# A change to a kernel

A Trainium2 kernel in raw Bass. Each change is traced through the code before it is run; then its result is given, and at the end why.

## The inputs

From the reference program:

~~~python
D_MODEL = 1024
BATCH = 1
SEQ = 1024
DEPTH = 2
DEC_BATCH = 8
DEC_SEQ = 8
PAST_LEN = 1024
PAGE_SIZE = 128
N_MIXERS = 2
N_A_LAYERS = (DEPTH + 1) // 2
N_B_LAYERS = DEPTH // 2
P_DIM = 256
EPS = 1e-6
ROPE_THETA = 10000.0
CHUNK = 128
A_WIDTH = 2 * D_MODEL
A_GROUPS = 8
A_GROUP_DIM = A_WIDTH // A_GROUPS
N_HEADS = 8
HEAD_DIM = D_MODEL // N_HEADS
N_KV_HEADS = 2
B_WIDTH = N_HEADS * HEAD_DIM
KV_WIDTH = N_KV_HEADS * HEAD_DIM
IDX_HEADS = 8
IDX_DIM = 64
TOPK_MAX = 256
Q_BLOCK = 128
B_SPLITS = (B_WIDTH, KV_WIDTH, KV_WIDTH, IDX_HEADS * IDX_DIM, IDX_DIM, IDX_HEADS, B_WIDTH)
B_IN = sum(B_SPLITS)
kernel_name = 'hybrid_gmlp_dsa_decode_step'
_drawn_inputs = setup_inputs
def setup_inputs(seed: int = 0) -> dict:
    key = jax.random.key(seed)
    ks = jax.random.split(key, 24)
    n_pages = PAST_LEN // PAGE_SIZE
    n_pool = (DEC_BATCH * n_pages * 5) // 4
    nrm = lambda k, shape, scale=1.0: jax.random.normal(k, shape, jnp.float32) * scale
    page_table = jax.random.permutation(ks[5], n_pool)[:DEC_BATCH * n_pages].reshape(DEC_BATCH, n_pages).astype(jnp.int32)
    return {
        'x_prompt': nrm(ks[0], (BATCH, SEQ, D_MODEL)),
        'x_sample': nrm(ks[1], (DEC_BATCH, DEC_SEQ, D_MODEL)),
        'cache_k': nrm(ks[2], (n_pool, N_B_LAYERS, PAGE_SIZE, N_KV_HEADS, HEAD_DIM)),
        'cache_v': nrm(ks[3], (n_pool, N_B_LAYERS, PAGE_SIZE, N_KV_HEADS, HEAD_DIM)),
        'cache_ik': nrm(ks[4], (n_pool, N_B_LAYERS, PAGE_SIZE, IDX_DIM)),
        'page_table': page_table,
        'p_prompt': nrm(ks[6], (DEPTH, BATCH, SEQ, P_DIM)),
        'p_sample': nrm(ks[7], (DEPTH, DEC_BATCH, DEC_SEQ, P_DIM)),
        'g_norm': 1.0 + nrm(ks[8], (DEPTH, D_MODEL), 0.05),
        'w_in_a': nrm(ks[9], (N_A_LAYERS, D_MODEL, 3 * A_WIDTH), D_MODEL ** -0.5),
        'w_s_a': nrm(ks[10], (N_A_LAYERS, A_GROUPS, CHUNK, CHUNK), CHUNK ** -0.5),
        'b_s_a': 1.0 + nrm(ks[11], (N_A_LAYERS, A_GROUPS, CHUNK), 0.1),
        'g_v_a': 1.0 + nrm(ks[12], (N_A_LAYERS, A_WIDTH), 0.05),
        'w_out_a': nrm(ks[13], (N_A_LAYERS, A_WIDTH, D_MODEL), A_WIDTH ** -0.5),
        'w_in_b': nrm(ks[14], (N_B_LAYERS, D_MODEL, B_IN), D_MODEL ** -0.5),
        'g_q_b': 1.0 + nrm(ks[15], (N_B_LAYERS, HEAD_DIM), 0.05),
        'g_k_b': 1.0 + nrm(ks[16], (N_B_LAYERS, HEAD_DIM), 0.05),
        'g_ik_b': 1.0 + nrm(ks[17], (N_B_LAYERS, IDX_DIM), 0.05),
        'w_out_b': nrm(ks[18], (N_B_LAYERS, B_WIDTH, D_MODEL), B_WIDTH ** -0.5),
        'g_pe': 1.0 + nrm(ks[19], (DEPTH, D_MODEL), 0.05),
        'w_pe_gate': nrm(ks[20], (DEPTH, D_MODEL, D_MODEL), D_MODEL ** -0.5),
        'w_pe_proj': nrm(ks[21], (DEPTH, P_DIM, D_MODEL), P_DIM ** -0.5),
    }
def setup_inputs(seed=0):
    import zlib
    import numpy as np
    out = dict(_drawn_inputs(seed))
    spreads = {}
    factors = {'g_q_b': 8.0, 'g_pe': 5.063}
    for name, (base, spread) in spreads.items():
        noise = np.random.default_rng([zlib.crc32(name.encode()), seed]).standard_normal(out[name].shape)
        drawn = base * np.exp(spread * noise) if base else spread * noise
        out[name] = __import__('jax').numpy.asarray(drawn.astype(out[name].dtype))
    for name, factor in factors.items():
        out[name] = (out[name] * factor).astype(out[name].dtype)
    return out
~~~

## The kernel

This version passes the check below. Parts that the changes do not touch are left out, as marked.

~~~python
from contextlib import ExitStack
import numpy as np
import concourse.bass as bass
from concourse import mybir
F32 = mybir.dt.float32
F32R = mybir.dt.float32r
BF16 = mybir.dt.bfloat16
I32 = mybir.dt.int32
U32 = mybir.dt.uint32
ALU = mybir.AluOpType
ACT = mybir.ActivationFunctionType
AX = mybir.AxisListType
P = 128
D = 1024
KD = D // P
SEQ, DEC_B, DEC_T = 1024, 8, 8
NS = DEC_B * DEC_T
NT = NS + SEQ
TP = NT + 4
NC3 = TP // 3
CHUNK = 128
NBLK = SEQ // CHUNK
# ... lines 23 to 30 left out
NH, DH, NKV, REP = 8, 128, 2, 4
IH, ID = 8, 64
# ... lines 33 to 37 left out
BANK = 512
GROUPS = [(0, 576, 4, True), (576, 516, 4, False)]
# ... lines 40 to 57 left out
        self.sems, self.before = sems, before
    def __getitem__(self, name):
        return self.sems[name]
    def at(self, name, value):
        return self.before[name] + value
class Tally:
    def __init__(self, eng, sem):
        self.eng, self.sem, self.n, self.i, self.per = eng, sem, 0, 0, 0
    def link(self, instruction):
        instruction.then_inc(self.sem, 1)
        self.n += 1
        self.eng.wait_ge(self.sem, self.i * self.per + self.n)
    def enter(self, i, per):
        self.i, self.per, self.at = i, per, self.n
    def leave(self, trips):
        assert self.n - self.at == self.per, (self.n - self.at, self.per)
        self.n = self.at + self.per * trips
        self.i = self.per = 0
def hybrid_trunk(nc, x_prompt, x_sample, cache_k, cache_v, cache_ik, page_table, p_prompt, p_sample,
# ... lines 77 to 81 left out
    with ctx:
        def sem(name):
            return ctx.enter_context(nc.semaphore(name))
        at = [(nc.sbuf_base + 63) // 64 * 64]
# ... lines 86 to 99 left out
        ident = fixed("ident", [P, P])
# ... lines 101 to 113 left out
        rbc = fixed("rbc", [P, TP])
# ... lines 115 to 118 left out
        D0, END = at[0], nc.sbuf_usable_end
# ... lines 120 to 147 left out
        H1 = D0 + 2 * KD * TP * 4
# ... lines 149 to 162 left out
        qT = pl("qT", [P, NH, TP])
        sc = pl("sc", [P, block_off(NBLK)])
        scs = pl("scs", [NS, SLS])
        swp = pl("swp", [P, TP])
        tq = pl("tq", [P, TP])
        sqt = pl("sqt", [P, TP])
# ... lines 169 to 176 left out
        pl = region(H1, H1 + NH * TP * 4)
        iqT = pl("iqT", [P, IH // 2, TP])
        csI, snI = pl("csI", [P, TP]), pl("snI", [P, TP])
        ikT = pl("ikT", [P, TP])
        iwT = nc.alloc_sbuf_tensor_at("iwT", [IH, TP], F32, offset=H1 + NH * TP * 4)
        pl = region(X0, X0 + KD * TP * 4)
# ... lines 183 to 189 left out
        pl = region(X0, X0 + KD * TP * 4)
        kT = pl("kT", [P, NKV, TP])
        vtok = pl("vtok", [P, 9, NKV * DH])
        csQ, snQ = pl("csQ", [P, TP]), pl("snQ", [P, TP])
        qb = pl("qb", [P, DEC_B, NKV, NS])
        kout = nc.alloc_sbuf_tensor_at("kout", [P, 9, NKV * DH], F32, offset=H1 + (IH // 2) * TP * 4)
        pl = region(D0, H1)
# ... lines 197 to 200 left out
        Ps = pl("Ps", [NS, SLS])
        PsT = pl("PsT", [P, 9, NS])
        amx, anb, asm, ars = (pl(n, [P, NBLK * NH]) for n in ("amx", "anb", "asm", "ars"))
        smx, snb, ssm, srs, qcol, nqcol = (pl(n, [NS, DEC_B]) for n in ("smx", "snb", "ssm", "srs", "qcol", "nqcol"))
        d8 = pl("d8", [NS, DEC_T])
# ... lines 206 to 213 stand in the diff
        def slot3(s):
            return PS[:, 3 * s:3 * s + 3, 0:NC3]
        def as3(ap):
            return ap.rearrange("p (b n) -> p b n", b=3)
        w_raw = [sem("w_raw0"), sem("w_raw1")]
        w_hi, w_lo = sem("w_hi"), sem("w_lo")
        w_used = sem("w_used")
        cst, cst_dma = sem("cst"), sem("cst_dma")
        dv, av, gv_ = sem("dv"), sem("av"), sem("gp_own")
        x_in = [sem(f"x_in{s}") for s in range(3)]
        x_tr, x_sq, x_ev, x_eva, x_dg = (sem(n) for n in ("x_tr", "x_sq", "x_ev", "x_eva", "x_dg"))
        ws_in, ws_tr, ws_ev, bd_in, gvb_in = (sem(n) for n in
                                                     ("ws_in", "ws_tr", "ws_ev", "bd_in", "gvb_in"))
        norm = {n: sem(f"norm_{n}") for n in ("sum", "rt", "hf", "hi", "lo")}
        turns = [Turn(norm, {n: (0, 2, 4, 7, 10)[t] if n in ("sum", "rt") else KD * t for n in norm})
                 for t in range(5)]
        nA, nG, nB = turns[0:2], [turns[2], turns[4]], turns[3]
        gmlp = {n: sem(f"A_{n}") for n in ("vev", "vtr", "vst", "vsq", "rv", "vs", "mix", "mt", "sz", "ut",
                                           "y", "yhi", "ylo", "xup")}
        sA = [Turn(gmlp, {n: g * {"vsq": 5, "rv": 1, "xup": KD}.get(n, KA) for n in gmlp}) for g in range(2)]
        vo_ok, vo_st = sem("vo_ok"), sem("vo_st")
        embed_sems = {n: sem(f"G_{n}") for n in ("pin", "pein", "ptr", "phi", "plo", "wph", "wpl", "pe", "sig",
# ... lines 236 to 238 left out
        stat = sem("stat")
        xs_out, xs_in, tabI, tabQ, pt_in = (sem(n) for n in ("xs_out", "xs_in", "tabI", "tabQ", "pt_in"))
        iq = {n: sem(f"iq_{n}") for n in ("swa", "t1d", "add")}
        qq = {n: sem(f"qq_{n}") for n in ("swa", "t1d", "add", "st", "end", "rt")}
        kk_ = {n: sem(f"k_{n}") for n in ("swa", "t1d", "sum", "rt", "done", "vev", "st")}
        tt_tr, tt_ev = sem("tt_tr"), sem("tt_ev")
        iw_tr, iw_ev = sem("iw_tr"), sem("iw_ev")
        sc_mm, sc_re, sc_ad, sc_ok = sem("sc_mm"), sem("sc_re"), sem("sc_ad"), sem("sc_ok")
# ... lines 247 to 253 stand in the diff
        kvp = [sem("kvp0"), sem("kvp1")]
        oy = {n: sem(f"oy_{n}") for n in ("y", "hi", "lo", "xup")}
        oy_turn = Turn(oy, {"lo": 0})
        xs = nc.dram_tensor("xs", [P, KD * TP], F32).ap()
        zs = nc.dram_tensor("zs", [KD, P, TP], F32).ap()
        tab = {n: nc.inline_tensor(a, name=n).ap() for n, a in
               zip(("tcI", "tsI", "tcQ", "tsQ"), rope_tables(ID // 2, 2) + rope_tables(DH // 2, 1))}
        STEPS = [(b, h) for b in range(NBLK) for h in range(NH)]
        PIECES = [(n, b, h, m) for n, (b, h) in enumerate(STEPS) for m in range((b + 4) // 4)]
        FIRST = [next(i for i, x in enumerate(PIECES) if x[0] == n) for n in range(len(STEPS))] + [len(PIECES)]
        SCORES = [(b, c, h) for b in range(2, NBLK) for c in range((b + 4) // 4) for h in range(IH)]
        y_tr, y_ev = sem("y_tr"), sem("y_ev")
        y_st = [sem("y_st0"), sem("y_st1")]
# ... lines 267 to 286 left out
        def norm_pe(pe, s, cols):
            for c, (a, n) in enumerate(cols):
                if c >= 2:
                    pe.wait_ge(s["rt"], s.at("rt", c - 1))
                nc.tensor.matmul(PS[:, 6 + c % 2, 0:n], ones[:], acc[:, a:a + n],
                                 start=True, stop=True).then_inc(s["sum"], 1)
        def norm_act(act, s, cols, hi):
            for c, (a, n) in enumerate(cols):
                act.wait_ge(s["sum"], s.at("sum", c + 1))
                nc.scalar.activation(rbc[:, a:a + n], PS[:, 6 + c % 2, 0:n], ACT.Sqrt,
                                     bias=eps[:], scale=1.0 / D).then_inc(s["rt"], 1)
# ... lines 298 to 301 left out
        def norm_dve(dve, own, s, cols, g, hf, hi, lo):
            a, n = cols[0][0], sum(c[1] for c in cols)
            dve.wait_ge(s["rt"], s.at("rt", len(cols)))
            own.link(nc.vector.reciprocal(rbc[:, a:a + n], rbc[:, a:a + n]))
            for k in range(KD + 1):
                if k < KD:
                    if k >= 2:
                        dve.wait_ge(s["lo"], s.at("lo", k - 1))
                    nc.vector.scalar_tensor_tensor(hf(k), xT[:, k, a:a + n], g(k), rbc[:, a:a + n],
                                                   ALU.mult, ALU.mult).then_inc(s["hf"], 1)
# ... lines 312 to 316 left out
        def group_cols(g):
            c0, n, _, _ = GROUPS[g]
# ... lines 319 to 321 left out
        def _(sp):
# ... lines 323 to 351 left out
            def gate_loads(layer):
# ... lines 353 to 355 left out
                sp.wait_ge(nG[layer]["sum"], nG[layer].at("sum", 3))
# ... lines 357 to 366 left out
            sp.wait_ge(nB["sum"], nB.at("sum", 3))
# ... lines 368 to 371 left out
            sp.wait_ge(nB["hf"], nB.at("hf", KD))
# ... lines 373 to 377 left out
            for b in range(DEC_B):
                if b >= 2:
                    sp.wait_ge(ss_["tr"], b - 1)
# ... lines 381 to 400 left out
            for base, off in ((U_Q, 0), (U_Z, ZOFF)):
                with sp.Fori(1 if base == U_Q else 0, NH // 2) as i:
                    for ff in range(2):
                        unit((base + ff) % 2, base + 2 * i + ff, pair(w_in_b[0], off, i, ff))
            for ff in range(2):
# ... lines 406 to 411 stand in the diff
                    page = sp.value_load(ptab[0:1, b * NPAGE + g:b * NPAGE + g + 1],
                                         min_val=0, max_val=cache_k.shape[0] - 1)
                    for dst, src in ((kpg, cache_k), (vpg, cache_v)):
                        sp.dma_start(dst[b % 2][:, g, :],
# ... lines 416 to 427 stand in the diff
            gate_loads(1)
            sp.wait_ge(kk_["st"], 16 * 6)
        @block.gpsimd
        def _(pool):
            own = Tally(pool, gv_)
# ... lines 433 to 435 left out
            nc.gpsimd.memset(xT[:, :, NT:TP], 0.0).then_inc(cst, 1)
            nc.gpsimd.memset(ss[:], 1.0).then_inc(cst, 1)
            nc.gpsimd.memset(sv[:], 1.0).then_inc(cst, 1)
            own.link(nc.gpsimd.memset(ident[:], 0.0))
            nc.gpsimd.affine_select(out=ident[:], in_=ident[:], compare_op=ALU.not_equal, fill=1.0, base=0,
# ... lines 441 to 467 left out
            for g in range(2):
                c0, n, _, _ = GROUPS[g]
# ... lines 470 to 473 left out
                pool.wait_ge(nA[g]["sum"], nA[g].at("sum", 2))
# ... lines 475 to 485 left out
            def gate_pool(layer, last):
                s, base = sG[layer], U_GATE[layer]
                pool.wait_ge(nG[layer]["sum"], nG[layer].at("sum", 3))
                own.link(nc.gpsimd.memset(acc[:], 0.0))
                nc.gpsimd.memset(pThi[:, :, NT:TP].bitcast(F32), 0.0).then_inc(s["plo"], 1)
                nc.gpsimd.memset(pTlo[:, :, NT:TP].bitcast(F32), 0.0).then_inc(s["plo"], 1)
# ... lines 492 to 504 left out
                else:
# ... lines 506 to 509 left out
                    own.leave(KD // 2)
# ... lines 511 to 519 left out
            nc.gpsimd.memset(iqb[:], 0.0).then_inc(ss_["pre"], 1)
            nscore = 0
            for b in range(2, NBLK):
                nscore += IH * ((b + 4) // 4)
                pool.wait_ge(sc_ad, nscore)
                d = slice(block_off(b) + b * P, block_off(b) + (b + 1) * P)
# ... lines 526 to 532 left out
                                    in_=new.rearrange("p (b t) -> p b t", t=DEC_T), compare_op=ALU.is_ge,
                                    fill=MASKED, base=DEC_T - 1, pattern=[[DEC_T, DEC_B], [0, DEC_T]],
                                    channel_multiplier=-1).then_inc(ss_["ok"], 1)
            for u in range(U_K + 1, U_Q + 1):
                split_lo(pool, u % 2, u)
            for base in (U_Q, U_Z):
# ... lines 539 to 545 stand in the diff
                for ff in range(2):
                    split_lo(pool, (U_O + ff + 1) % 2, U_O + 2 * i + ff + 1)
                    pool.wait_ge(oy["xup"], 2 * i + ff + 3)
                    add_squares(sqt[:], bass.ds(2 * i + ff, 1), 0, TP)
            own.leave(KD // 2)
            pool.sem_inc(stat, 1)
            gate_pool(1, True)
        @block.scalar
        def _(act):
# ... lines 555 to 560 left out
            act.sem_inc(z_ev, 2)
            act.wait_ge(cst, 7)
            for j in range(9):
# ... lines 564 to 570 left out
                nc.scalar.activation(xT[:, 4:8, c0:c0 + n],
                                     PSF[:, (2 * (j % 3) + 1) * BANK:(2 * (j % 3) + 2) * BANK]
# ... lines 573 to 578 left out
            for g in range(2):
# ... lines 580 to 600 left out
                nc.scalar.activation(rv[:], sv[:], ACT.Sqrt, bias=eps[:], scale=1.0 / AW).then_inc(s["rv"], 1)
# ... lines 602 to 661 left out
            with act.Fori(0, IH // 4) as i:
                for ff in range(2):
# ... lines 664 to 668 left out
                    swap(swp, ff, ID // 2, None).then_inc(iq["swa"], 1)
# ... lines 670 to 672 left out
            nc.scalar.activation(as3(sqt[0:ID, :]), slot3(0)[0:ID], ACT.Square).then_inc(kk_["swa"], 1)
# ... lines 674 to 679 left out
            def roots(n, dim):
                for c, (a, m) in enumerate(ALL_COLS):
                    act.wait_ge(kk_["sum"], 3 * n + c + 1)
# ... lines 683 to 685 left out
            for m, (b, c, h) in enumerate(SCORES):
# ... lines 687 to 690 left out
                nc.scalar.activation(pring[m % 2][:, 0:n], PS[:, m % 6, 0:n], ACT.Relu).then_inc(sc_re, 1)
            def ikT_evac(b):
                act.wait_ge(ss_["tr"], b + 1)
                if b >= 2:
                    act.wait_ge(ss_["mm"], b - 1)
                nc.scalar.activation(ikTb[b % 2][:], PSF[:, 6 * BANK:8 * BANK], ACT.Copy).then_inc(ss_["ev"], 1)
# ... lines 697 to 699 left out
            for b in range(DEC_B):
# ... lines 701 to 703 left out
                if b:
                    act.wait_ge(ss_["sum"], b)
                nc.scalar.activation(rels[:], PSF[0:NS, 3 * BANK:3 * BANK + SLS], ACT.Relu).then_inc(ss_["re"], 1)
            for g in range(NKV):
# ... lines 708 to 714 left out
                nc.scalar.activation(as3(sqt[:]), slot3(u % 2), ACT.Square).then_inc(kk_["swa"], 1)
                swap(swp, u % 2, DH // 2, gqk[:, 1:2]).then_inc(kk_["swa"], 1)
                roots(1 + g, DH)
            for g in range(NKV):
# ... lines 719 to 724 left out
                nc.scalar.activation(as3(sqt[:]), slot3(u % 2), ACT.Copy).then_inc(kk_["vev"], 1)
            act.wait_ge(tt_tr, 15)
            with act.Fori(0, NH // 2) as i:
                for ff in range(2):
# ... lines 729 to 735 left out
                    nc.scalar.activation(as3(sqt[:]), slot3(slot), ACT.Square)
                    swap(swp, slot, DH // 2, gqk[:, 0:1]).then_inc(qq["swa"], 1)
            act.wait_ge(qq["end"], 1)
            for rows, j in ((NS, slice(0, 1)), (P, slice(1, 9))):
                nc.scalar.activation(qs[0:rows, j, :], PS[0:rows, 7, 0:9 * NH].rearrange("p (j h) -> p j h", h=NH)[:, j],
                                     ACT.Sqrt, bias=eps[0:rows], scale=1.0 / DH).then_inc(qq["rt"], 1)
            act.wait_ge(qq["add"], 9)
            for f in range(KD):
                split_hi(act, (U_Z + f + 1) % 2, (U_Z + f + 1) // 2 + 1, U_Z + f + 1)
                act.wait_ge(w_used, U_Z + f + 1)
                if f >= 2:
                    act.wait_ge(z_st[f % 2], 16 * (f // 2))
                nc.scalar.activation(as3(zst[f % 2][:]), slot3((U_Z + f) % 2), ACT.Silu).then_inc(z_ev, 1)
                act.wait_ge(z_ev, f + 3)
                act.dma_start(zs[f], zst[f % 2][:]).then_inc(z_st[f % 2], 16)
            def pieces_out(n):
                for i in range(FIRST[n], FIRST[n + 1]):
                    _, b, h, m = PIECES[i]
                    k = min(4, b + 1 - 4 * m)
                    act.wait_ge(at_["tr"], i + 1)
                    if h % REP == 0 and n >= REP:
                        act.wait_ge(at_["pv"], n // REP)
                    nc.scalar.activation(PTs[:, 4 * m:4 * m + k, h % REP, :],
                                         PS[:, 4 + i % 2, 0:k * P].rearrange("p (k q) -> p k q", q=P),
                                         ACT.Copy).then_inc(at_["pt"], 1)
# ... lines 761 to 767 stand in the diff
            pieces_out(len(STEPS) - 1)
            act.wait_ge(sa["qc"], 1)
            nc.scalar.activation(qcol[:], PS[0:NS, 3, 0:DEC_B], ACT.Copy)
            nc.scalar.activation(nqcol[:], PS[0:NS, 3, 0:DEC_B], ACT.Copy, scale=-1.0).then_inc(sa["qc"], 1)
            def kT_evac(b):
                act.wait_ge(sa["kt"], b + 1)
                if b:
                    act.wait_ge(sa["s"], b)
                for g in range(NKV):
                    last = nc.scalar.activation(kTb[:, g, :], PSF[:, (4 + 2 * g) * BANK:(6 + 2 * g) * BANK], ACT.Copy)
                last.then_inc(sa["ke"], 1)
            kT_evac(0)
            for b in range(DEC_B):
                act.wait_ge(sa["nb"], b + 1)
                if b:
                    act.wait_ge(sa["tr"], b)
                nc.scalar.activation(Ps[:], PSF[0:NS, 0:SLS], ACT.Exp, bias=snb[:, b:b + 1], scale=qcol[:, b:b + 1],
                                     accum_out=ssm[:, b:b + 1]).then_inc(sa["ex"], 1)
                if b + 1 < DEC_B:
                    kT_evac(b + 1)
                act.wait_ge(sa["tr"], b + 1)
                if b:
                    act.wait_ge(sa["pv"], b)
                nc.scalar.activation(PsT[:, 0:8, :].rearrange("p k n -> p (k n)"), PS[:, 3, :], ACT.Copy)
                nc.scalar.activation(PsT[0:NS, 8, :], PS[0:NS, 2, 2 * NS:3 * NS], ACT.Copy).then_inc(sa["pt"], 1)
            for f in range(KD):
                act.wait_ge(oy["y"], f + 1)
                nc.scalar.activation(hhi[:, f, :], qT[:, f, :], ACT.Copy).then_inc(oy["hi"], 1)
            with act.Fori(0, KD // 2) as i:
# ... lines 797 to 803 left out
        def _(dve):
# ... lines 805 to 813 left out
            dve.sem_inc(oy["xup"], 2)
            dve.wait_ge(cst, 7)
            dve.wait_ge(cst_dma, 16 * 10)
            for j in range(9):
# ... lines 818 to 823 left out
                nc.vector.tensor_scalar(acc[0:n, c0:c0 + n], ident[0:n, 0:n], ss[0:n, j:j + 1], None,
                                        ALU.mult).then_inc(x_dg, 1)
            for g in range(2):
# ... lines 827 to 847 left out
                if has_s:
                    dve.wait_ge(gvb_in, 16)
                    nc.vector.scalar_tensor_tensor(
                        v_out[:].rearrange("p (f d) -> p f d", d=P), v_raw[0:NS, :, 4 * P:5 * P], rv[0:NS, 4:5],
                        gvb[:].rearrange("p (f d) -> p f d", d=P), ALU.mult, ALU.mult).then_inc(vo_ok, 1)
# ... lines 853 to 943 left out
            def rotate(s, used, f, slot, dst, cs, sn, g):
# ... lines 945 to 954 left out
                nc.vector.tensor_tensor(dst, tq[:], swp[:], ALU.add).then_inc(s["add"], 1)
# ... lines 956 to 968 left out
            nc.vector.tensor_tensor(ikT[:], ikT[:], rbc[:], ALU.mult).then_inc(kk_["done"], 1)
            def tokens_out(n, dst, width, off=0):
                for m in range(3):
# ... lines 972 to 975 left out
                    else:
                        nc.vector.tensor_copy(dst[0:NS, 0, off:off + width], PS[0:NS, 6, 0:width]).then_inc(tt_ev, 1)
# ... lines 978 to 984 left out
            dve.wait_ge(ss_["pre"], 1)
# ... lines 986 to 995 left out
            last.then_inc(ss_["pre"], 1)
            nc.vector.tensor_copy(repb[:].rearrange("p b (h t) -> p b h t", t=DEC_T),
                                  idv.broadcast_to((NS, DEC_B, NH, DEC_T))).then_inc(ss_["pre"], 1)
            for m, (b, c, h) in enumerate(SCORES):
# ... lines 1000 to 1002 left out
                if h == 0:
                    nc.vector.tensor_scalar(x, pring[m % 2][:, 0:n], iwt[:, 1 + b, h:h + 1], None,
                                            ALU.mult).then_inc(sc_ad, 1)
                else:
                    dve.wait_ge(sc_ad, m)
                    nc.vector.scalar_tensor_tensor(x, pring[m % 2][:, 0:n], iwt[:, 1 + b, h:h + 1], x,
                                                   ALU.mult, ALU.add).then_inc(sc_ad, 1)
            dve.wait_ge(ss_["sum"], DEC_B)
            nc.vector.tensor_copy(scs[:], PSF[0:NS, 0:SLS]).then_inc(ss_["cp"], 1)
            dve.wait_ge(tabQ, 32)
            for g in range(NKV):
# ... lines 1014 to 1023 left out
                own.link(nc.vector.tensor_tensor(kT[:, g, :], tq[:], rbc[:], ALU.mult))
# ... lines 1025 to 1031 left out
            def count(op, against):
                for rows, x, j in AREAS:
                    n = x.shape[1]
                    own.link(nc.vector.tensor_scalar(rbc[0:rows, 0:n], x,
# ... lines 1036 to 1040 left out
            own.link(nc.vector.tensor_scalar(tbit[:], sgn[:], -1.0, 1.0, ALU.mult, ALU.add))
            own.link(nc.vector.tensor_scalar(tbit[:], tbit[:], 31, 31, ALU.logical_shift_left, ALU.arith_shift_right))
            own.link(nc.vector.tensor_scalar(tbit[:], tbit[:], 0x7FFFFFFF, None, ALU.bitwise_and))
            own.link(nc.vector.tensor_scalar(sgn[:], sgn[:], 2.0, -1.0, ALU.mult, ALU.add))
            own.link(nc.vector.memset(cnt[NS:P, 6:7], 0.0))
            own.link(nc.vector.memset(bitc[:], 1 << 30))
            def search_bit():
                own.link(nc.vector.tensor_tensor(cand[:], tbit[:], bitc[:], ALU.bitwise_xor))
                own.link(nc.vector.tensor_tensor(thr[:], cand[:].bitcast(F32), sgn[:], ALU.mult))
                count(ALU.is_ge, thr)
                own.link(nc.vector.scalar_tensor_tensor(mbit[:], cnt[:], TOPK - 0.5, bitc[:], ALU.is_ge, ALU.mult))
                own.link(nc.vector.tensor_tensor(tbit[:], tbit[:], mbit[:], ALU.bitwise_xor))
                own.link(nc.vector.tensor_scalar(bitc[:], bitc[:], 1, None, ALU.logical_shift_right))
# ... lines 1054 to 1065 stand in the diff
                dve.wait_ge(qq["rt"], 2)
# ... lines 1067 to 1077 stand in the diff
            own.link(nc.vector.tensor_scalar(need[:], cnt[:], -1.0, float(TOPK), ALU.mult, ALU.add))
            for q in range(2):
                dve.wait_ge(z_st[q], 16 * (KD // 2))
            for rows, x, j in AREAS:
                n = x.shape[1]
                eq, cum, se = swp[0:rows, 0:n], tq[0:rows, 0:n], sqt[0:rows, 0:n]
                own.link(nc.vector.tensor_scalar(eq, x, thr[0:rows, j:j + 1], None, ALU.is_equal))
                own.link(nc.vector.tensor_tensor_scan(cum, eq, eq, 0.0, ALU.add, ALU.max))
                own.link(nc.vector.scalar_tensor_tensor(se, cum, need[0:rows, j:j + 1], eq, ALU.is_le, ALU.mult))
                own.link(nc.vector.scalar_tensor_tensor(cum, x, thr[0:rows, j:j + 1], se, ALU.is_gt, ALU.add))
                out = x if rows == P else scs[:].bitcast(BF16)[:, 0:SLS]
                own.link(nc.vector.tensor_scalar(out, cum, 1.0, BIG, ALU.subtract, ALU.mult))
            dve.wait_ge(cs_ok, 1)
            def mask_and_max(n):
                b, h = STEPS[n]
# ... lines 1093 to 1102 stand in the diff
            def normalise(n):
                b, h = STEPS[n]
# ... lines 1105 to 1111 stand in the diff
            def heads_out(i):
                b, g = i // NKV, i % NKV
                c0 = tile_cols(1 + b)[0]
                dve.wait_ge(at_["pv"], i + 1)
# ... lines 1116 to 1126 stand in the diff
                    nc.vector.tensor_copy(
                        qb[:, :, g, 32 * g + 8 * q:32 * g + 8 * q + 8],
                        qT[:, REP * g + q, 0:NS].rearrange("p (b t) -> p b t", t=DEC_T))
            idb = ident[0:NS, 0:NS].rearrange("p (b t) -> p b t", t=DEC_T)
            nc.vector.reduce_sum(bd8[:], idb, axis=AX.X)
            own.link(nc.vector.reduce_sum(d8[:], idb.rearrange("p b t -> p t b"), axis=AX.X))
            nc.vector.tensor_tensor(qa8[:], d8[:].unsqueeze(1).broadcast_to((NS, NH, DEC_T)),
                                    qs[0:NS, 0, :].unsqueeze(2).broadcast_to((NS, NH, DEC_T)), ALU.mult).then_inc(sa["pre"], 1)
            for b in range(DEC_B):
                dve.wait_ge(sa["s"], b + 1)
                own.link(nc.vector.reduce_max(smx[:, b:b + 1], PSF[0:NS, 0:SLS], axis=AX.X))
                dve.wait_ge(sa["qc"], 2)
                nc.vector.tensor_tensor(snb[:, b:b + 1], smx[:, b:b + 1], nqcol[:, b:b + 1], ALU.mult).then_inc(sa["nb"], 1)
                dve.wait_ge(sa["ex"], b + 1)
                own.link(nc.vector.reciprocal(srs[:, b:b + 1], ssm[:, b:b + 1]))
                nc.vector.tensor_scalar(Ps[:], Ps[:], srs[:, b:b + 1], None, ALU.mult).then_inc(sa["nr"], 1)
# ... lines 1143 to 1152 stand in the diff
            with dve.Fori(0, KD // 2) as i:
                for ff in range(2):
                    f = 2 * i + ff
                    dve.wait_ge(w_used, U_O + f + 1)
                    x = xT[:, bass.ds(f, 1), :].rearrange("p o (b n) -> p (o b) n", b=3)
                    nc.vector.tensor_tensor(x, slot3((U_O + ff) % 2), x, ALU.add).then_inc(oy["xup"], 1)
            gate_dve(1, True)
        @block.tensor
        def _(pe):
# ... lines 1162 to 1165 left out
            for j in range(9):
# ... lines 1167 to 1171 left out
                for k in range(KD):
                    tr = nc.tensor.transpose(PS[:, 2 * (j % 3) + k // 4, (k % 4) * P:(k % 4) * P + n],
                                             xstage[0:n, j % 3, k * P:(k + 1) * P], ident[0:n, 0:n])
                tr.then_inc(x_tr, 1)
            pe.wait_ge(ws_in, 16)
            for q in range(NGRP):
                tr = nc.tensor.transpose(PS[:, 6 + q // 4, (q % 4) * P:(q % 4 + 1) * P], wsraw[:, q, :], ident[:])
                if q % 4 == 3:
                    tr.then_inc(ws_tr, 1)
# ... lines 1181 to 1184 left out
            for g in range(2):
# ... lines 1186 to 1197 left out
                def v_transpose(f, ff):
                    pe.wait_ge(s["vev"], s.at("vev", f + 3))
                    pe.wait_ge(s["vst"], s.at("vst", f + 1))
                    for c in range(nch):
                        tr = nc.tensor.transpose(PS[:, 4 + 2 * ff, c * P:(c + 1) * P],
                                                 vtmp[ff][:, po + c * P:po + (c + 1) * P], ident[:])
                    if has_s:
                        tr = nc.tensor.transpose(PS[0:NS, 5 + 2 * ff, 0:P], vtmp[ff][:, 0:NS], ident[:])
                    tr.then_inc(s["vtr"], 1)
# ... lines 1207 to 1246 left out
            def gate_pe(layer, last):
# ... lines 1248 to 1250 left out
                for kk in range(2):
                    for m in range(3):
                        for j in (range(1 + 4 * m, 5 + 4 * m) if m < 2 else (0,)):
                            rows = NS if j == 0 else P
                            q = (j - 1) % 4 if j else 0
                            tr = nc.tensor.transpose(PS[:, 3 * kk + m, q * P:q * P + rows],
# ... lines 1257 to 1276 left out
                def transpose_out(f, ff):
                    pe.wait_ge(s["xup"], s.at("xup", f + 2))
                    for m in range(3):
                        pe.wait_ge(y_ev, 3 * f + 1 + m // 2)
                        for q in range(4 if m < 2 else 1):
                            c0, _ = tile_cols(1 + 4 * m + q if m < 2 else 0)
                            tr = nc.tensor.transpose(PS[:, 6 + m % 2, q * P:(q + 1) * P], xo[:, ff, c0:c0 + P],
# ... lines 1284 to 1331 left out
            def tokens(n, src, rows):
                for m in range(3):
                    if 3 * n + m >= 2:
                        pe.wait_ge(tt_ev, 3 * n + (1 if m == 2 else 0))
                    for q in range(4 if m < 2 else 1):
                        c0, cn = tile_cols(1 + 4 * m + q if m < 2 else 0)
                        tr = nc.tensor.transpose(PS[0:cn, 6 + m % 2, q * rows:(q + 1) * rows], src(c0, cn),
# ... lines 1339 to 1345 left out
            for j in range(9):
                c0, cn = tile_cols(j)
                tr = nc.tensor.transpose(PS[0:cn, 7, j * IH:(j + 1) * IH], iwT[:, c0:c0 + cn], ident[0:IH, 0:IH])
            tr.then_inc(iw_tr, 1)
# ... lines 1350 to 1360 left out
            pe.wait_ge(ss_["pre"], 3)
            for b in range(DEC_B):
                tr = nc.tensor.transpose(PS[0:NS, 5, b * NS:(b + 1) * NS], sbT[:, b, :], ident[0:NS, 0:NS])
            tr.then_inc(ss_["wt"], 1)
            PARTS = ((0, BANK), (BANK, BANK), (2 * BANK, NS))
            def ik_pages(b):
# ... lines 1367 to 1371 left out
                for g in range(NPAGE):
                    tr = nc.tensor.transpose(PS[:, 6 + g // 4, (g % 4) * P:(g % 4 + 1) * P],
                                             ikpg[b % 2][:, g].rearrange("p q d -> p (q d)"), ident[:])
                tr.then_inc(ss_["tr"], 1)
            def weigh(b):
# ... lines 1377 to 1380 left out
                mm.then_inc(ss_["sum"], 1)
# ... lines 1382 to 1418 left out
            with pe.Fori(0, NH // 2 - 1) as i:
# ... lines 1420 to 1423 left out
            q_unit(NH - 1, 1)
            q_sums(NH - 2)
            q_sums(NH - 1)
            pe.wait_ge(qq["st"], NH + 1)
            pe.sem_inc(qq["end"], 1)
            pe.wait_ge(qq["swa"], NH + 2)
            pe.wait_ge(qq["t1d"], NH + 2)
            with pe.Fori(0, KD // 2) as i:
                for ff in range(2):
                    pe.wait_ge(z_ev, 2 * i + ff + 1)
                    full_unit(U_Z + 2 * i + ff, (U_Z + ff) % 2)
            def logits(n):
                b, h = STEPS[n]
                w, c0 = (b + 1) * P, tile_cols(1 + b)[0]
                if n >= 2:
                    pe.wait_ge(at_["mx"], n - 1)
                for a in range(0, w, BANK):
                    m = min(BANK, w - a)
                    mm = nc.tensor.matmul(PS[:, 2 * (n % 2) + a // BANK, 0:m], qT[:, h, c0:c0 + P],
                                          kT[:, h // REP, NS + a:NS + a + m], start=True, stop=True)
                mm.then_inc(at_["s"], 1)
            pe.wait_ge(z_ev, KD + 2)
# ... lines 1446 to 1454 stand in the diff
                    if i >= 2:
# ... lines 1456 to 1462 stand in the diff
                    pe.wait_ge(at_["pt"], FIRST[n + 1])
                    if i >= 2:
                        pe.wait_ge(at_["o"], i - 1)
                    for k in range(b + 1):
                        mm = nc.tensor.matmul(PS[:, 6 + i % 2, :], vtok[:, 1 + k, g * DH:(g + 1) * DH],
                                              PTs[:, k].rearrange("p r q -> p (r q)"), start=k == 0, stop=k == b)
                    mm.then_inc(at_["pv"], 1)
            pe.wait_ge(at_["o"], NBLK * NKV)
            pe.wait_ge(sa["pre"], 1)
            nc.tensor.matmul(PS[0:NS, 3, 0:DEC_B], qa8[:].rearrange("p h t -> p (h t)"), bd8[:], start=True,
                             stop=True).then_inc(sa["qc"], 1)
            def k_pages(b):
                pe.wait_ge(kvp[b % 2], 16 * 2 * NPAGE * (b // 2 + 1))
                if b:
                    pe.wait_ge(sa["ke"], b)
                for g in range(NKV):
                    for j in range(NPAGE):
                        tr = nc.tensor.transpose(PS[:, 4 + 2 * g + j // 4, (j % 4) * P:(j % 4 + 1) * P],
                                                 kpg[b % 2][:, j, g * DH:(g + 1) * DH], ident[:])
                tr.then_inc(sa["kt"], 1)
            k_pages(0)
            pe.wait_ge(sa["qc"], 2)
            for b in range(DEC_B):
                pe.wait_ge(sa["ke"], b + 1)
                if b:
                    pe.wait_ge(sa["ex"], b)
                    pe.wait_ge(sa["pt"], b)
# ... lines 1490 to 1495 left out
                mm.then_inc(sa["s"], 1)
                if b + 1 < DEC_B:
                    k_pages(b + 1)
                pe.wait_ge(sa["nr"], b + 1)
                if b:
                    pe.wait_ge(sa["o"], b)
                for j in range(NPAGE):
                    nc.tensor.transpose(PS[:, 3, j * NS:(j + 1) * NS], Ps[:, j * P:(j + 1) * P], ident[0:NS, 0:NS])
                nc.tensor.transpose(PS[0:NS, 2, 2 * NS:3 * NS], Ps[:, PAST:SLS], ident[0:NS, 0:NS]).then_inc(sa["tr"], 1)
                pe.wait_ge(sa["pt"], b + 1)
# ... lines 1506 to 1511 left out
                mm.then_inc(sa["pv"], 1)
            pe.wait_ge(sa["o"], DEC_B)
            with pe.Fori(0, KD // 2) as i:
                for ff in range(2):
                    pe.wait_ge(oy["xup"], 2 * i + ff + 1)
# ... lines 1517 to 1538 left out
~~~

## The check

Each version is built for the chip and then run in the instruction-level simulator with its race detector on. The run must end, and the outputs must be finite and agree with the reference within bounds. A version can fail by a data race, a semaphore race, a deadlock, NaN or inf, wrong values, a read of memory that it has not written, or a refusal by the build. The simulator fills memory that was never written with NaN and refuses most reads of bytes that still belong to an earlier tile.

## Change 1, to the kernel above

~~~diff
--- before.py
+++ after.py
@@ -206,8 +206,13 @@
         bd8 = pl("bd8", [NS, DEC_B])
         qa8 = pl("qa8", [NS, NH, DEC_T])
         need = nc.alloc_sbuf_tensor_at("need", [P, 7], F32, offset=D0)
-        pring = [swp, tq]
+        pring = [swp, tq, sqt, rbc]
+        NR = len(pring)
         zst = [swp, tq]
+        ROW = (TP * 4 + 31) // 32 * 32
+        zb = [nc.alloc_sbuf_tensor_at(f"zb{f}", [P, TP], F32,
+                                      offset=(H1 + NH * TP * 4 if f < 3 else D0) + f % 3 * ROW)
+              for f in range(6)] + [swp, tq]
         ptab = fixed_ptab
         PS = ctx.enter_context(nc.psum_tensor("PS", [P, 8, BANK], F32))
         PSF = PS[:].rearrange("p b n -> p (b n)")
@@ -247,7 +252,7 @@
         ikp = [sem("ikp0"), sem("ikp1")]
         ss_ = {n: sem(f"ss_{n}") for n in ("pre", "tr", "ev", "mm", "re", "sum", "wt", "cp", "ok")}
         cs_ok = sem("cs_ok")
-        z_ev, z_in = sem("z_ev"), [sem("z_in0"), sem("z_in1")]
+        z_ev, z_in = sem("z_ev"), [sem(f"z_in{f}") for f in range(KD)]
         z_st = [sem("z_st0"), sem("z_st1")]
         at_ = {n: sem(f"at_{n}") for n in ("s", "mx", "nb", "ex", "nr", "tr", "pt", "pv", "o")}
         sa = {n: sem(f"sa_{n}") for n in ("pre", "qc", "kt", "ke", "s", "mx", "nb", "ex", "nr", "tr", "pt", "pv", "o")}
@@ -406,6 +411,12 @@
                 unit((U_O + ff) % 2, U_O + ff, slab(w_out_b[0], 0, ff * P))
             sp.wait_ge(w_used, U_O)
             for b in range(DEC_B):
+                if b == 4:
+                    for q in range(2):
+                        sp.wait_ge(z_st[q], 16 * (KD // 2))
+                    sp.wait_ge(sa["pre"], 1)
+                for f in range(2 * b - 8, 2 * b - 6) if b >= 4 else ():
+                    sp.dma_start(zb[f][:], zs[f]).then_inc(z_in[f], 16)
                 if b >= 2:
                     sp.wait_ge(sa["pv"], b - 1)
                 for g in range(NPAGE):
@@ -416,12 +427,6 @@
                                      src[bass.ds(page, 1), 0].rearrange("a s g d -> s (a g d)")).then_inc(kvp[b % 2], 16)
             sp.wait_ge(sa["o"], DEC_B)
             sp.dma_start(xT[:].rearrange("p f n -> p (f n)"), xs).then_inc(xs_in, 16)
-            for q in range(2):
-                sp.wait_ge(z_st[q], 16 * (KD // 2))
-            for f in range(KD):
-                if f >= 2:
-                    sp.wait_ge(oy["y"], f - 1)
-                sp.dma_start(zst[f % 2][:], zs[f]).then_inc(z_in[f % 2], 16)
             with sp.Fori(1, KD // 2) as i:
                 for ff in range(2):
                     unit((U_O + ff) % 2, U_O + 2 * i + ff, pair(w_out_b[0], 0, i, ff))
@@ -539,7 +544,7 @@
                 with pool.Fori(0, NH // 2) as i:
                     for ff in range(2):
                         split_lo(pool, (base + ff + 1) % 2, base + 2 * i + ff + 1)
-            pool.wait_ge(nB["sum"], nB.at("sum", 3))
+            pool.wait_ge(sa["pre"], 1)
             own.link(nc.gpsimd.memset(acc[:], 0.0))
             with pool.Fori(0, KD // 2) as i:
                 own.enter(i, 4)
@@ -761,7 +766,7 @@
             for n, (b, h) in enumerate(STEPS):
                 w = (b + 1) * P
                 act.wait_ge(at_["nb"], n + 1)
-                nc.scalar.activation(pring[n % 2][:, 0:w], pring[n % 2][:, 0:w], ACT.Exp, bias=anb[:, n:n + 1],
+                nc.scalar.activation(pring[n % NR][:, 0:w], pring[n % NR][:, 0:w], ACT.Exp, bias=anb[:, n:n + 1],
                                      scale=qs[:, 1 + b, h:h + 1], accum_out=asm[:, n:n + 1]).then_inc(at_["ex"], 1)
                 if n:
                     pieces_out(n - 1)
@@ -1054,12 +1059,12 @@
             BIT_LINKS = 5 + 7
             dve.wait_ge(kk_["st"], 16 * 6)
             with dve.Fori(0, NH // 2) as i:
-                own.enter(i, 2 + 2 * 2 * BIT_LINKS)
+                own.enter(i, 2 + 2 * 1 * BIT_LINKS)
                 for ff in range(2):
                     f = 2 * i + ff
                     rotate(qq, U_Q + f, f, (U_Q + ff) % 2, qT[:, bass.ds(f, 1), :].rearrange("p o n -> p (o n)"),
                            csQ, snQ, gqk[:, 0:1])
-                    for _ in range(2):
+                    for _ in range(1):
                         search_bit()
             own.leave(NH // 2)
             for rows, j in ((NS, slice(0, 1)), (P, slice(1, 9))):
@@ -1067,11 +1072,11 @@
                 own.link(nc.vector.reciprocal(qs[0:rows, j, :], qs[0:rows, j, :]))
                 own.link(nc.vector.tensor_scalar(qs[0:rows, j, :], qs[0:rows, j, :], DH ** -0.5, None, ALU.mult))
                 own.link(nc.vector.tensor_scalar(nqs[0:rows, j, :], qs[0:rows, j, :], -1.0, None, ALU.mult))
-            with dve.Fori(0, 8) as i:
+            with dve.Fori(0, 12) as i:
                 own.enter(i, 2 * BIT_LINKS)
                 for _ in range(2):
                     search_bit()
-            own.leave(8)
+            own.leave(12)
             dve.wait_ge(w_used, U_O)
             own.link(nc.vector.tensor_tensor(thr[:], tbit[:].bitcast(F32), sgn[:], ALU.mult))
             count(ALU.is_gt, thr)
@@ -1093,10 +1098,10 @@
                 w = (b + 1) * P
                 off = caus[:, 2 * P - w:2 * P] if b < 2 else sc[:, block_off(b):block_off(b + 1)]
                 dve.wait_ge(at_["s"], n + 1)
-                if n >= 2:
-                    dve.wait_ge(at_["tr"], FIRST[n - 1])
+                if n >= NR:
+                    dve.wait_ge(at_["tr"], FIRST[n - NR + 1])
                 nc.vector.tensor_tensor_reduce(
-                    out=pring[n % 2][:, 0:w], in0=PSF[:, 2 * (n % 2) * BANK:2 * (n % 2) * BANK + w], in1=off,
+                    out=pring[n % NR][:, 0:w], in0=PSF[:, 2 * (n % 2) * BANK:2 * (n % 2) * BANK + w], in1=off,
                     scale=1.0, scalar=-3.0e38, op0=ALU.add, op1=ALU.max, accum_out=amx[:, n:n + 1]).then_inc(at_["mx"], 1)
                 dve.wait_ge(at_["mx"], n + 1)
                 nc.vector.tensor_tensor(anb[:, n:n + 1], amx[:, n:n + 1], nqs[:, 1 + b, h:h + 1], ALU.mult).then_inc(at_["nb"], 1)
@@ -1105,7 +1110,7 @@
                 w = (b + 1) * P
                 dve.wait_ge(at_["ex"], n + 1)
                 own.link(nc.vector.reciprocal(ars[:, n:n + 1], asm[:, n:n + 1]))
-                nc.vector.tensor_scalar(pring[n % 2][:, 0:w], pring[n % 2][:, 0:w], ars[:, n:n + 1], None,
+                nc.vector.tensor_scalar(pring[n % NR][:, 0:w], pring[n % NR][:, 0:w], ars[:, n:n + 1], None,
                                         ALU.mult).then_inc(at_["nr"], 1)
                 if h % REP == REP - 1 and n >= REP:
                     heads_out(n // REP - 1)
@@ -1116,11 +1121,15 @@
                 nc.vector.tensor_copy(qT[:, REP * g:REP * g + REP, c0:c0 + P],
                                       PS[:, 6 + i % 2, :].rearrange("p (r q) -> p r q", q=P)).then_inc(at_["o"], 1)
             mask_and_max(0)
+            mask_and_max(1)
             for n in range(len(STEPS)):
-                if n + 1 < len(STEPS):
-                    mask_and_max(n + 1)
+                if n + 2 < len(STEPS):
+                    mask_and_max(n + 2)
                 normalise(n)
             heads_out(NBLK * NKV - 1)
+            def gate_z(f, cols):
+                dve.wait_ge(z_in[f], 16)
+                return nc.vector.tensor_tensor(qT[:, f, cols], qT[:, f, cols], zb[f][:, cols], ALU.mult)
             own.link(nc.vector.memset(qb[:], 0.0))
             for g in range(NKV):
                 for q in range(REP):
@@ -1143,10 +1152,14 @@
                 dve.wait_ge(sa["pv"], b + 1)
                 nc.vector.tensor_copy(qT[:, :, b * DEC_T:(b + 1) * DEC_T],
                                       PS[:, 3, 0:NS].rearrange("p (h t) -> p h t", t=DEC_T)).then_inc(sa["o"], 1)
+                for f in range(2 * b - 10, 2 * b - 8) if b >= 5 else ():
+                    own.link(gate_z(f, slice(NS, TP)))
+            own.link(gate_z(KD - 2, slice(NS, TP)))
+            own.link(gate_z(KD - 1, slice(NS, TP)))
             dve.wait_ge(sa["o"], DEC_B)
             for f in range(KD):
-                dve.wait_ge(z_in[f % 2], 16 * (f // 2 + 1))
-                nc.vector.tensor_tensor(qT[:, f, :], qT[:, f, :], zst[f % 2][:], ALU.mult).then_inc(oy["y"], 1)
+                gate_z(f, slice(0, NS)).then_inc(oy["y"], 1)
+                dve.wait_ge(oy["y"], f + 1)
                 dve.wait_ge(oy["hi"], f + 1)
                 nc.vector.tensor_tensor(hlo[:, f, :], qT[:, f, :], hhi[:, f, :].bitcast(F32), ALU.subtract).then_inc(oy["lo"], 1)
             dve.wait_ge(xs_in, 16)
@@ -1446,9 +1459,10 @@
             pe.wait_ge(qq["rt"], 2)
             pe.wait_ge(qq["add"], NH + 1)
             logits(0)
+            logits(1)
             for n, (b, h) in enumerate(STEPS):
-                if n + 1 < len(STEPS):
-                    logits(n + 1)
+                if n + 2 < len(STEPS):
+                    logits(n + 2)
                 pe.wait_ge(at_["nr"], n + 1)
                 for i in range(FIRST[n], FIRST[n + 1]):
                     m = PIECES[i][3]
@@ -1456,7 +1470,7 @@
                         pe.wait_ge(at_["pt"], i - 1)
                     for k in range(4 * m, min(4 * m + 4, b + 1)):
                         tr = nc.tensor.transpose(PS[:, 4 + i % 2, (k - 4 * m) * P:(k - 4 * m + 1) * P],
-                                                 pring[n % 2][:, k * P:(k + 1) * P], ident[:])
+                                                 pring[n % NR][:, k * P:(k + 1) * P], ident[:])
                     tr.then_inc(at_["tr"], 1)
                 if h % REP == REP - 1:
                     i, g = n // REP, h // REP
~~~

### Trace

1. Hunks in the diff's order.
 - `pring` grows to `[swp, tq, sqt, rbc]`, with `NR` = 4. `zb` is eight z buffers: zb0-2 at `H1 + NH * TP * 4`, zb3-5 at `D0`, zb6-7 = swp, tq.
 - `z_in` becomes eight semaphores.
 - SP loads z inside its page loop from b = 4. The old z loads and their z_st and `oy["y"]` waits are removed.
 - The Pool acc memset waits on `sa["pre"]`.
 - Exp uses the ring of 4.
 - The search is split 8 + 24 bits.
 - mask, normalise, logits and the transposes run two steps ahead.
 - `gate_z` multiplies columns NS:TP during decode and columns 0:NS at the end.

2. Search count. Before: 4 trips × 2 × 2 = 16, plus 8 × 2 = 16, total 32. After: 4 × 2 × 1 = 8, plus 12 × 2 = 24, total 32. The Tally period `2 + 2 * 1 * BIT_LINKS` drops exactly two calls' links, since the two rotate links stay. `own.leave(12)` matches the Fori. The count is sound.

3. Is a ring slot overwritten too early? mask_and_max(4) reuses slot 0 and waits on `at_["tr"]` for FIRST[1], all pieces of step 0. For n = 63, FIRST[60] covers steps up to 59, and 59 % 4 = 63 % 4 = 3. The wait `at_["tr"], FIRST[n - NR + 1]` closes this.
 - sqt and rbc are 1092 columns wide against at most 1024 used.
 - Their previous DVE writers went through own.link. Pool's squares into acc read sqt only after `oy["xup"]` passes 2, in the output loop.

4. PSUM for logits two ahead. logits(n+2) rewrites banks 2*(n%2) and +1 after `at_["mx"] >= n+1`, so the mask read of step n has completed. logits(2) waits for mx 1, logits(63) for mx 62. Transposes use banks 4-5 and PV uses 6-7. Disjoint.

5. Can the deeper order lock? PE before logits(n+2) has finished step n-1, which needs nr n, given by normalise(n-1). DVE meets mask_and_max(n+2) only after that. If step n-1 ends a head group, PE needs pt FIRST[n]. ACT gives it after Exp(n), whose nb n+1 comes from mask_and_max(n), issued two trips earlier. heads_out(0) at n = 7 needs pv 1, given after step 3. No cycle.

6. SP z loads. b = 4 loads f 0,1; b = 5 loads 2,3; b = 6 loads 4,5; b = 7 loads 6,7. DVE uses f 0,1 at b = 5, 2,3 at b = 6, 4,5 at b = 7, and 6,7 afterwards. Each z_in[f] receives one 16 and is waited at 16. At b = 7 SP needs `sa["pv"]` 6, met before DVE stands at z_in[6]. The full count means that all data has landed, as the Trainium skill's "DMA: Bandwidth & Descriptors" states. The z_st wait orders the loads behind the stores to zs, and `sa["pre"]` places them behind attention. No deadlock.

7. Addresses. TP = 64 + 1024 + 4 = 1092, so a row is 4368 bytes and ROW = 4384. zb0-2 take 13152 bytes after qT. sc holds blocks 2 to 7, (3+4+5+6+7+8) × 128 × 4 = 16896 bytes if `block_off` packs them so, and its last reader precedes `sa["pre"]`. zb3-5 lie at D0 + 0, + 4384 and + 8768. The tensors first allocated at D0 for attention are in left-out lines. `need` already shares D0, and pages loaded from `w_used >= U_O` could not safely lie there.

8. Who else writes D0 before the last reads of zb3-5? The closing loop is
 `gate_z(f, slice(0, NS)).then_inc(oy["y"], 1)`
 `dve.wait_ge(oy["hi"], f + 1)`
 `nc.vector.tensor_tensor(hlo[:, f, :], ...)`
 and ACT runs `nc.scalar.activation(hhi[:, f, :], qT[:, f, :], ACT.Copy)` once `oy["y"] >= f + 1`. Where do hhi and hlo lie? Their declaration is left out, but `H1 = D0 + 2 * KD * TP * 4` makes D0..H1 exactly two [P, KD, TP] fp32 arrays, 69888 bytes. At this point qT occupies H1 onwards and is still read to form hlo, and xT is being reloaded from xs. sc at 16896 bytes cannot hold a 34944-byte array. The printed layout thus places the hi/lo pair over D0..H1, whichever of the two comes first.

9. Run that loop. f = 0: DVE finishes qT[:, 0, 0:64], y = 1; ACT writes hhi[:, 0, :], 4368 bytes; DVE waits for hi 1 and writes hlo[:, 0, :]. One of these covers D0..D0+4368, which is all of zb3. f = 1 covers D0+4368..8736, including zb4's first 256 bytes at D0+4384. f = 2 covers D0+8736..13104, including zb5's first 256 bytes at D0+8768.
 f = 3: `gate_z(3, slice(0, NS))` reads zb[3][:, 0:64] at D0..D0+256. Those bytes now hold the rounded or residual part of qT head 0, not silu(z). f = 4 and f = 5 read rows 1 and 2 of the same array likewise. Does a wait or a copy protect them? Only columns NS:TP were multiplied earlier; the first 64 stay in zb until here. The wait `z_in[f]` passes long before. Nothing reloads them.

10. Is it a race first? With hhi at D0, ACT's write for f = 0 is followed by `oy["hi"] >= 1` on DVE before gate_z(3), so the clobber is ordered and certain. With hlo at D0, `oy["lo"]` is not awaited by DVE, yet later hi waits and several DVE instructions lie between. The natural order, hhi first, gives finite, ordered, wrong operands. The old code kept z in swp/tq, outside this range.

11. Remaining: the Pool memset of acc moves later, with its wait given by DVE without needing Pool. qT columns NS:TP are multiplied on DVE while the decode scores use qb and `sa["o"]` writes columns 0:64. own.link orders the products before ACT reads qT after y.

12. Forecast: the ring, banks and counts hold. The fault met is zb3-5 overwritten by the split of heads 0 to 2 before their decode columns are used, giving finite wrong gates for heads 3 to 5 of all 64 sample tokens. The weakest link is the left-out declaration of hhi/hlo, and a race report is the lesser alternative.

Verdict before the run: it gives wrong values (chance of passing: 14 in 100).

### Result

The version read memory that it had not written, or went out of bounds.

~~~text
RuntimeError: Attempt to read data for sbuf tensor zb3_164 (id: 121) accessed memory that's potentially conflicting with
  - hhi_88 (line 95, 
~~~

## Trying a fix

Step 9 found this. The cut message pairs `zb3` with `hhi`, likely at `D0`: `gate_z(3, slice(0, NS))` reads bytes already rewritten by ACT. All eight sample-column products must finish before `oy["y"]` releases the first copy; this protects `zb4` and `zb5` too.

~~~diff
--- before.py
+++ after.py
@@ -1159,6 +1159,7 @@
             dve.wait_ge(sa["o"], DEC_B)
             for f in range(KD):
-                gate_z(f, slice(0, NS)).then_inc(oy["y"], 1)
-                dve.wait_ge(oy["y"], f + 1)
+                own.link(gate_z(f, slice(0, NS)))
+            dve.sem_inc(oy["y"], KD)
+            for f in range(KD):
                 dve.wait_ge(oy["hi"], f + 1)
                 nc.vector.tensor_tensor(hlo[:, f, :], qT[:, f, :], hhi[:, f, :].bitcast(F32), ALU.subtract).then_inc(oy["lo"], 1)
~~~

Each `own.link` waits for its product, so all reads of `zb` end before `oy["y"]` rises from 0 to 8. ACT then copies heads in order, and each `hlo` still waits for its `oy["hi"]`. The total of `oy["y"]` stays 8, and the Tally gains eight completed links outside any loop. The remaining risk is a second overlap or an ordering fault in left-out lines; a deadlock is unlikely because no product depends on ACT. Chance of passing: 83 in 100.

The patched version passed the check.

The pass confirms that `hhi` was released too early. The patched version, not run on a chip, cures the fault and adds more order than needed. "All eight sample-column products must finish" is too strong: besides each head's own product before its own copy, only those of `zb3` to `zb5` need to precede the copies that overwrite them. The place of `hhi` was inferred, because its declaration stands in left-out lines; the message shows only that it overlaps `zb3`.

## Why change 1 failed

The deciding rule is in the check: most reads of bytes that belong to another tile are refused, and this read was one of them. Before the change these reads took z from `zst`, that is `swp` and `tq`. Their addresses are in left-out lines, but the version before the change passed with the same closing copies, so the rows written there did not reach these reads.

By the code's order a chip would be harmed too (not run): heads 3 to 5 of the 64 sample columns would be multiplied by rounded qT values instead of silu(z).

The trace in hindsight. Steps 8 and 9 reached the right pair and the right bytes. Step 12 gave the wrong kind of failure. It followed the overwritten bytes into arithmetic, "finite wrong gates", and assumed that the simulator would hand them over. The check says that it "refuses most reads of bytes that still belong to an earlier tile". The two tiles are separate names at overlapping addresses, so the ordered read for f = 3 is stopped before any output is compared. Steps 9 and 10 had already shown that the clobber is ordered, which left that rule as the one met first.

Step 7's inference from `need` is sound but narrow: DVE writes `need` after the same wait, `w_used >= U_O`, that starts the page loads, so pages cannot share its 28 bytes. It does not clear the rest of the 13152 bytes of zb3 to zb5, whose other tenants are in left-out lines. The patched version keeps zb3 to zb5 at D0 and passes. The counts in steps 2 to 6 hold on recount. Step 1 is wrong on one point: only `logits` and `mask_and_max` run two steps ahead, while `normalise(n)` and the transposes stay at step n and merely index the ring by `NR`. The fault does not turn on it.

To carry over. When a change parks a buffer in a region that later code writes under another name, compare the bytes of each such write with those of every buffer still to be read. Where the overwrite is ordered before a read through the parked buffer's name, forecast a refused read in this simulator, which refuses most such reads, and wrong values on a chip.
